# A change to a kernel

A Trainium2 kernel in raw Bass. Each change is traced through the code before it is run; then its result is given, and at the end why.

## The inputs

From the reference program:

~~~python
D_MODEL = 1024
BATCH = 1
SEQ = 512
DEPTH = 2
DEC_BATCH = 8
DEC_SEQ = 4
PAST_LEN = 2048
PAGE_SIZE = 128
N_MIXERS = 2
N_NSA = (DEPTH + 1) // 2
N_GDN = DEPTH // 2
MEM_LEN = 256
HEAD_DIM = 64
NSA_HEADS = 12
NSA_KV_HEADS = 2
NSA_GROUP = NSA_HEADS // NSA_KV_HEADS
NSA_WIDTH = NSA_HEADS * HEAD_DIM
NSA_KV_COLS = NSA_KV_HEADS * HEAD_DIM
CMP_STRIDE = 16
CMP_BLOCK = 2 * CMP_STRIDE
CMP_HIDDEN = 128
SLC_BLOCK = 64
SLC_TOPN = 16
WINDOW = 512
SLC_QBLOCK = 64
WIN_QBLOCK = 128
GDN_HEADS = 6
GDN_DK = 128
GDN_DV = 128
GDN_WIDTH = GDN_HEADS * GDN_DV
GDN_CONV = 4
GDN_CONV_CH = 2 * GDN_HEADS * GDN_DK + GDN_HEADS * GDN_DV
GDN_CHUNK = 64
XA_HEADS = 4
XA_DIM = 64
XA_WIDTH = XA_HEADS * XA_DIM
MIX_WIDTH = NSA_WIDTH + XA_WIDTH
NSA_MIX_IN = NSA_WIDTH + 6 * NSA_KV_COLS + 3 * NSA_HEADS
NSA_IN = NSA_MIX_IN + XA_WIDTH
GDN_MIX_IN = GDN_CONV_CH + GDN_WIDTH + 2 * GDN_HEADS
GDN_IN = GDN_MIX_IN + XA_WIDTH
D_FF = 4 * D_MODEL
NORM_EPS = 1e-6
L2_EPS = 1e-6
NEG_INF = -1e30
~~~

The reference program's inputs, by name, type and shape:

~~~text
x_prompt: float32 [1, 512, 1024]
x_sample: float32 [8, 4, 1024]
mem_prompt: float32 [1, 256, 1024]
cache_nsa_kv: float32 [160, 128, 1, 4, 2, 64]
cache_nsa_win: float32 [8, 1, 512, 2, 2, 64]
state_gdn_s: float32 [8, 1, 6, 128, 128]
state_gdn_conv: float32 [8, 1, 3, 2304]
cache_mem_kv: float32 [8, 2, 256, 2, 4, 64]
page_table: int32 [8, 16]
norm_mix_g: float32 [2, 1024]
norm_mem_g: float32 [2, 1024]
w_mem_kv: float32 [2, 1024, 512]
nsa_w_in: float32 [1, 1024, 1828]
cmp_pe_k: float32 [1, 32, 64]
cmp_w1_k: float32 [1, 32, 64, 128]
cmp_w2_k: float32 [1, 128, 64]
cmp_pe_v: float32 [1, 32, 64]
cmp_w1_v: float32 [1, 32, 64, 128]
cmp_w2_v: float32 [1, 128, 64]
gdn_w_in: float32 [1, 1024, 3340]
gdn_conv_w: float32 [1, 4, 2304]
gdn_a_log: float32 [1, 6]
gdn_dt_bias: float32 [1, 6]
gdn_norm_g: float32 [1, 128]
w_out: float32 [2, 1024, 1024]
norm_ffn_g: float32 [2, 1024]
w_up: float32 [2, 1024, 4096]
w_down: float32 [2, 4096, 1024]
final_norm_g: float32 [1024]
~~~

## The kernel

This version passes the check below. Parts that the changes do not touch are left out, as marked.

~~~python
from contextlib import ExitStack
import numpy as np
import concourse.bass as bass
from concourse import mybir
F32 = mybir.dt.float32
I32 = mybir.dt.int32
ALU = mybir.AluOpType
ACT = mybir.ActivationFunctionType
AX = mybir.AxisListType
P = 128
D = 1024
KT = D // P
TP, NS, DT = 512, 8, 4
TS = NS * DT
TT_ = TP + TS
HALF = TT_ // 2
MEM = 256
NKV, NG, HD = 2, 6, 64
NPAGE, PAGE = 16, 128
PAST = NPAGE * PAGE
NPHYS = (NS * NPAGE * 5 + 3) // 4
# ... lines 22 to 27 left out
GH = 6
EPS = 1e-6
NEG = -1e30
FFT = 4 * D // P
NSA_T, GDN_T = 15, 27
# ... lines 33 to 35 left out
GQ, GK, GV, GZ, XQ1, BA = 0, 6, 12, 18, 24, 26
class Table:
    def __init__(self, *parts):
        self.at, self.size = {}, 0
        for name, *shape in parts:
            n = int(np.prod(shape))
            self.at[name] = (self.size, tuple(shape))
            self.size += n
COMMON = Table(("ident", P), ("ones", P), ("g_mix", 2, KT), ("g_mem", 2, KT), ("g_ffn", 2, KT), ("g_fin", KT),
               ("pe", 2, 16), ("w2", 2, HD), ("conv_w", 18, 4), ("g_o", 1), ("a_log", GH), ("dt_bias", GH),
               ("eps", 1), ("one", 1), ("onecol", 47))
# ... lines 47 to 54 stand in the diff
    names = "abcd"[:len(shape)]
    return ap.rearrange(f"p ({' '.join(names)}) -> p {' '.join(names)}", **dict(zip(names[1:], shape[1:])))
class Arena:
    def __init__(self, t, lo, hi):
        self.t, self.lo, self.hi = t, lo, hi
    def take(self, *shape, rows=P):
        n = int(np.prod(shape))
        assert self.lo + n <= self.hi, (self.lo, n, self.hi)
        ap = self.t[0:rows, self.lo:self.lo + n]
        self.lo += n
        return view(ap, *shape)
# ... lines 66 to 70 left out
        self.eng, self.sem, self.n = eng, sem, 0
# ... lines 72 to 75 left out
def bcast(ap, *shape):
    while len(ap.shape) < len(shape):
        ap = ap.unsqueeze(len(ap.shape))
    return ap.to_broadcast(list(shape))
def build(nc, x_in, mem_in, w_in, common_in, prompt_in, sample_in, gdn_in, pages_in, win_in, mcache_in, conv_in,
          state_in, table_in, y_out, kv_out, win_out, conv_out_p, conv_out_s, state_out_p, state_out_s, mem_out):
    with ExitStack() as ctx:
        sem = lambda name: ctx.enter_context(nc.semaphore(name))
        TOTAL = 53060
        sbuf = ctx.enter_context(nc.sbuf_tensor("sbuf", [P, TOTAL], F32))
        pages_sb = ctx.enter_context(nc.sbuf_tensor("page_table", [1, NS * NPAGE], I32))
        psum = ctx.enter_context(nc.psum_tensor("psum", [P, 8, 512], F32))
        bank = lambda b: psum[:, b, :]
# ... lines 89 to 92 left out
        _, C = top.table(COMMON)
# ... lines 94 to 105 left out
        mixT = hT
# ... lines 107 to 134 left out
        CX = NKV * TP // 16 + 2
# ... lines 136 to 183 left out
        u = view(sbuf[:, pj0 + 8192 - FFT * TT_:pj0 + 8192], FFT, TT_)
        a = big()
        gproj = a.take(GDN_T, TT_)
        gdn_b = a
# ... lines 188 to 194 stand in the diff
        spl = a.take(5, GH)
        nea = a.take(GH)
        small_end = a.lo
        mkv[1] = a.take(1024)
# ... lines 199 to 202 left out
        a = rest()
        sacc, stmp = a.take(18, NS, DT), a.take(18, NS, DT)
        cacc = gdn_b.take(2, TP)
        rinv = rstd[:, 0:HALF]
# ... lines 207 to 222 stand in the diff
        in_cmp = [sem(f"in_cmp{s}") for s in range(2)]
        in_pages = [sem(f"in_pages{s}") for s in range(2)]
        in_mcache, in_mkv1, in_conv = sem("in_mcache"), sem("in_mkv1"), sem("in_conv")
        in_state = [sem(f"in_state{i}") for i in range(3)]
# ... lines 227 to 229 left out
        mem_sq, mem_ss, mem_std, memn_ready, memkv_ready = map(sem, ("mem_sq", "mem_ss", "mem_std", "memn_ready",
# ... lines 231 to 235 left out
        sq_ready, sq_used, ss_done, std_ready, h_ready = map(sem, ("sq_ready", "sq_used", "ss_done", "std_ready",
                                                                   "h_ready"))
        xs_ready, xm_ready, xp_ready, xt_done, xpt_ready, xo_done, mix_mem = map(
            sem, ("xs_ready", "xm_ready", "xp_ready", "xt_done", "xpt_ready", "xo_done", "mix_mem"))
# ... lines 240 to 245 left out
        pt_done, pt_ready, po_done, prompt_done = map(sem, ("pt_done", "pt_ready", "po_done", "prompt_done"))
# ... lines 247 to 249 left out
        qb_ready, vnew_done, vnew_ready, sc_done, cmax_ready, cexp_ready, cp_ready, imp_done = map(
            sem, ("qb_ready", "vnew_done", "vnew_ready", "sc_done", "cmax_ready", "cexp_ready", "cp_ready",
                  "imp_done"))
        smax_ready, sexp_ready, sp_ready, spt_done, spt_ready, so_done, seq_done = map(
            sem, ("smax_ready", "sexp_ready", "sp_ready", "spt_done", "spt_ready", "so_done", "seq_done"))
# ... lines 255 to 273 stand in the diff
        wbase, obase, src, free_at = {}, {}, [], []
        w = o = n_src = 0
        for name, n in GEMMS:
# ... lines 277 to 295 left out
        ident, ones = C["ident"], C["ones"]
        block = ctx.enter_context(nc.Block())
        @block.sync
        def _(sp):
# ... lines 300 to 326 left out
            def sequence(s):
                at = [sp.value_load(pages_sb[0:1, s * NPAGE + p:s * NPAGE + p + 1], min_val=0, max_val=NPHYS - 1)
# ... lines 329 to 348 left out
            sp.wait_ge(mix_mem, 5)
# ... lines 350 to 366 left out
            for h in range(GH):
                if h == 0:
                    sp.wait_ge(conv_done, 19)
                    sp.wait_ge(mix_mem, 10)
# ... lines 371 to 373 left out
                sp.dma_start(sg[h % 3], state_in[h]).then_inc(in_state[h % 3], 16)
# ... lines 375 to 377 left out
        def _(pool):
# ... lines 379 to 390 left out
            pool.wait_ge(sup_done, 8)
            pool.dma_start(state_out_p, st_p).then_inc(stored, 16)
            for h in range(GH):
                pool.wait_ge(snew_ready, h + 1)
                pool.dma_start(state_out_s[h], sg[h % 3]).then_inc(state_stored[h % 3], 16)
# ... lines 396 to 403 left out
            for b in range(3):
                pool.wait_ge(state_stored[b], 16 * (GH // 3))
        ident, ones = C["ident"], C["ones"]
# ... lines 407 to 410 left out
        def compress_prompt(pe):
# ... lines 412 to 415 left out
            for kind in range(2):
                for half in range(2):
                    at = CX * (2 * kind + half)
# ... lines 419 to 593 left out
        def dve_nsa_prompt(dve, own):
            tt, ts, stt = dve.tensor_tensor, dve.tensor_scalar, dve.scalar_tensor_tensor
# ... lines 596 to 740 left out
        def hidden_units(act, s, sums, kvc):
# ... lines 742 to 749 left out
            f(vc[:, s % 2, :], kvc[0:NCB, P:2 * P], ACT.Copy).then_inc(kvc_ready, 1)
# ... lines 751 to 755 left out
        def act_nsa_sample(act, own):
# ... lines 757 to 769 left out
            for s in range(NS):
# ... lines 771 to 774 left out
                f(grt, bank(7)[0:ROWS, 256:292], ACT.Copy).then_inc(vnew_ready, 1)
                act.wait_ge(cmax_ready, s + 1)
                cmp_ = low[:, S_CMP:S_CMP + NCB]
                f(cmp_, cmp_, ACT.Exp, bias=stl[:, 0:1], accum_out=stl[:, 1:2]).then_inc(cexp_ready, 1)
                w = low[:, S_WIN:S_WIN + WIN + DT]
                act.wait_ge(wmax_ready, s + 1)
                f(w, w, ACT.Exp, bias=stl[:, 4:5], accum_out=stl[:, 6:7]).then_inc(wexp_ready, 1)
                act.wait_ge(spt_done, 4 * s + 1)
                f(pts[:, 16:20, :].rearrange("p j r -> p (j r)"), bank(3)[:, 0:4 * ROWS], ACT.Copy)
                f(ptn[:, 1, :], bank(3)[0:DT, 4 * ROWS:5 * ROWS], ACT.Copy).then_inc(spt_ready, 1)
# ... lines 785 to 795 left out
                f(ptn[:, 0, :], bank(4)[0:DT, 64:128], ACT.Copy).then_inc(spt_ready, 1)
                if s < NS - 1:
                    hidden(s + 1)
        def dve_nsa_sample(dve, own):
# ... lines 800 to 815 left out
            for s in range(NS):
# ... lines 817 to 838 left out
                tt(ssc[:, 0:PAST2], banks(0, 2), ST["b_slc"], ALU.add).then_inc(slc_biased, 1)
# ... lines 840 to 880 left out
        CHUNKS = [(P, slice(P * i, P * (i + 1)), 3, 3) for i in range(4)] + [(TS, slice(TP, TT_), 1, 0)]
        HALVES = ((0, 3), (3, 6))
        BA_, BB, BC, BD = (3, 4), (5, 6), (0, 1), (2, 7)
# ... lines 884 to 895 left out
        def spread_rows(pe, first, tiles, turn):
            pe.wait_ge(cn_rec, turn)
            for c in range(tiles):
                if c >= 2:
                    pe.wait_ge(cn_ready, first + c - 1)
# ... lines 901 to 906 left out
        def pe_gdn(pe):
            mm = pe.matmul
            n = [Inverse(), Inverse()]
            pe.wait_ge(mix_mem, 10)
            for j in range(4):
# ... lines 912 to 951 stand in the diff
                        last = pe.transpose(bank(BB[x])[0:R, y], qd[0:R, h, 0:R], ident[0:R, 0:R])
                    last.then_inc(tr_done, 1)
                sub = lambda t: (lambda h: t[0:R, h, 0:R])
                for x in range(2):
                    n[x].dve += 1
                for k in range(squares):
# ... lines 958 to 963 stand in the diff
                        n[x].act += 1
                        n[x].dve += 1
                        if not k:
                            pe.wait_ge(tr_ready, 2 * ci + x + 1)
                        pe.wait_ge(inv_act[x], n[x].act)
                        product(x, BC, sub(pw), sub(tt_), R, R).then_inc(inv_pe[x], 1)
                for x in range(2 if merges else 0):
                    pe.wait_ge(inv_dve[x], n[x].dve)
                    h0, h1 = HALVES[x]
# ... lines 973 to 976 left out
                for k in range(merges):
                    for x in range(2):
                        if k:
                            pe.wait_ge(inv_dve[x], n[x].dve)
                        product(x, BA_, sub(pw), sub(tt_), R, R).then_inc(inv_pe[x], 1)
                    for x in range(2):
                        n[x].act += 1
                        pe.wait_ge(inv_act[x], n[x].act)
                        if k:
                            n[x].dve += 1
                            pe.wait_ge(inv_dve[x], n[x].dve)
# ... lines 988 to 992 left out
                for x in range(2):
                    pe.wait_ge(inv_dve[x], n[x].dve)
                    pe.wait_ge(vb_ready, 2 * ci + x + 1)
                    product(x, BD, lambda h: kbg[0:R, h, :], sub(tt_), R).then_inc(wt_done, 1)
                if R == P:
                    for x, (h0, h1) in enumerate(HALVES):
                        pe.wait_ge(nwt_ready, 2 * ci + x + 1)
                        for h in range(h0, h1):
                            o = bank(BA_[x])[:, P * (h - h0):P * (h - h0 + 1)]
# ... lines 1002 to 1007 stand in the diff
                            o = bank(BB[x])[:, P * (h - h0):P * (h - h0 + 1)]
                            mm(o, st_p[:, h, :], qg[:, h, :], start=True, stop=False)
                            last = mm(o, vnw[:, h, :], qt_[:, h, :], start=False, stop=True)
# ... lines 1011 to 1034 stand in the diff
                    if h:
                        pe.wait_ge(snew_ready, h)
                    for b in range(2):
                        last = mm(bank(6 + b), kdec[0:R, h, :], vx[:, 4 * b:4 * b + 4, :], start=True, stop=True)
                    last.then_inc(snew_mm, 1)
# ... lines 1040 to 1044 left out
            pe.wait_ge(oc_ready, 9)
            pe.wait_ge(snew_ready, GH)
            row_sums(pe, 12, 6)
            spread_rows(pe, 12, 6, 2)
            pe.wait_ge(cn_ready, 18)
# ... lines 1050 to 1054 left out
        def row_roots(act, first, tiles, scale):
            act.wait_ge(cn_ss, first + tiles)
            act.activation(rinv[0:2 * tiles, :], bank(7)[0:2 * tiles, 0:HALF], ACT.Sqrt,
                           bias=C["eps"][0:2 * tiles, :], scale=scale).then_inc(cn_std, 1)
        def act_gdn(act, own):
            f = act.activation
            n = [Inverse(), Inverse()]
            act.wait_ge(gate_pre, 1)
            f(beta, ban[:, :, 0:GH], ACT.Sigmoid)
# ... lines 1064 to 1085 stand in the diff
                    return f(dst[0:rows, h0:h1, 0:width], view(bank(pair[x])[0:rows, 0:width * (h1 - h0)], h1 - h0, width),
                             ACT.Copy, scale=scale)
                for k in range(squares):
                    for x in range(2):
                        n[x].pe += 1 if k == squares - 1 else 2
                        act.wait_ge(inv_pe[x], n[x].pe)
                        out(x, pw, BA_, R, R).then_inc(inv_act[x], 1)
                        n[x].pe += 1
                for x in range(2 if merges else 0):
                    n[x].pe += 1
                    act.wait_ge(inv_pe[x], n[x].pe)
                    out(x, tn, BB, R, R).then_inc(inv_act[x], 1)
                for k in range(merges):
                    for x in range(2):
                        n[x].pe += 1
                        act.wait_ge(inv_pe[x], n[x].pe)
                        out(x, zz, BA_, R, R).then_inc(inv_act[x], 1)
                        n[x].pe += 1
                for x in range(2):
                    act.wait_ge(wt_done, 2 * ci + x + 1)
                    out(x, nwt, BD, R, scale=-1.0).then_inc(nwt_ready, 1)
                if R == P:
                    for x in range(2):
                        act.wait_ge(vn_done, 2 * ci + x + 1)
                        out(x, vnw, BA_, P).then_inc(vn_ready, 1)
# ... lines 1111 to 1122 stand in the diff
        def dve_convolution(dve, own):
            tt, ts, stt = dve.tensor_tensor, dve.tensor_scalar, dve.scalar_tensor_tensor
            w = C["conv_w"]
            done = evac_base["gdn_in"]
# ... lines 1127 to 1151 left out
        def row_reciprocals(dve, rows, turn):
            dve.wait_ge(cn_std, turn)
            dve.reciprocal(rinv[0:rows, :], rinv[0:rows, :]).then_inc(cn_rec, 1)
        def dve_gdn(dve, own):
            tt, ts, stt = dve.tensor_tensor, dve.tensor_scalar, dve.scalar_tensor_tensor
            n = [Inverse(), Inverse()]
            own(dve.memset(ban, 0.0))
            dve.wait_ge(ba_done, 1)
            dve.tensor_copy(ban[:, 0:4, :], view(bank(6)[:, 0:64], 4, 16)[:, :, 0:12])
            own(dve.tensor_copy(ban[0:TS, 4, :], bank(6)[0:TS, 64:76]))
            a_ = ban[:, :, GH:2 * GH]
# ... lines 1163 to 1170 stand in the diff
                stt(out=x, in0=x, scalar=P ** -0.5 if c < GK else 1.0, in1=both(c % 2), op0=ALU.mult,
# ... lines 1172 to 1225 stand in the diff
                    if k < squares - 1:
                        for x in range(2):
                            n[x].pe += 2
                            dve.wait_ge(inv_pe[x], n[x].pe)
                            dve.tensor_copy(half(pwt, x), from_bank(BB, x))
                    for x in range(2):
                        n[x].pe += 1 if k < squares - 1 else 2
                        dve.wait_ge(inv_pe[x], n[x].pe)
                        dve.wait_ge(inv_dve[x], n[x].dve)
                        if k == squares - 1 and merges:
# ... lines 1236 to 1242 stand in the diff
                        dve.wait_ge(inv_dve[x], n[x].dve)
                        if k < merges - 1:
                            tt(half(pw, x), half(bm, x), heads(GC["off"][:, k + 1, :], 3), ALU.mult)
                        add(tt_, BC, x).then_inc(inv_dve[x], 1)
                        n[x].dve += 1
                        if k < merges - 1:
# ... lines 1249 to 1276 stand in the diff
                dve.wait_ge(cn_bc, 12 + c + 1)
                x = halves_of(mixT[:, c, :])
                own(stt(out=x, in0=x, scalar=C["g_o"], in1=both(c % 2), op0=ALU.mult, op1=ALU.mult))
                tt(mixT[:, c, :], mixT[:, c, :], gproj[:, GZ + c, :], ALU.mult).then_inc(cn_ready, 1)
        @block.tensor
        def _(pe):
            mm = pe.matmul
            def square_sums(n, k, at=None):
                at = k if at is None else at
                pe.wait_ge(sq_ready, at + n * KT + 1)
# ... lines 1287 to 1290 left out
            def gemm(name, ktiles, rhs, inputs=None, norm=None):
# ... lines 1292 to 1294 left out
                def tile(i, j, t):
# ... lines 1296 to 1299 left out
                    for k in range(ktiles):
# ... lines 1301 to 1304 left out
                        if ktiles == KT:
                            lhs = view(ring[slot], KT, 256)[:, k, P * (j % 2):P * (j % 2 + 1)]
                        else:
                            lhs = view(ring[slot], 16, P)[:, k % 16, :]
# ... lines 1309 to 1354 left out
            def memory_attention(l):
# ... lines 1356 to 1383 left out
                def values(n):
# ... lines 1385 to 1393 left out
                    if n:
                        pe.wait_ge(mix_mem, 5 * l + n)
# ... lines 1396 to 1448 left out
        def _(act):
# ... lines 1450 to 1481 left out
            def up_out(l):
                with act.Fori(0, 16) as i:
                    for j in range(2):
                        dst = u[:, bass.ds(2 * i + j, 1), :].rearrange("p a n -> p (a n)")
# ... lines 1486 to 1503 left out
            def memory_attention(l):
                b = mb[l]
                def exps(n):
                    heads = 4 if n < 4 else 1
# ... lines 1508 to 1515 left out
                def turned(n):
# ... lines 1517 to 1521 left out
                    heads = 4 if n < 4 else 1
# ... lines 1523 to 1552 left out
            for b in range(3):
                act.wait_ge(state_stored[b], 16 * (GH // 3))
# ... lines 1555 to 1557 left out
        def _(dve):
            own = Chain(dve, chain_dve)
            tt, ts, stt = dve.tensor_tensor, dve.tensor_scalar, dve.scalar_tensor_tensor
# ... lines 1561 to 1566 left out
            def residual(name):
                for t in range(8):
                    dve.wait_ge(pe_out, obase[name] + t + 1)
                    x = halves_of(xT[:, t, :])
                    tt(x, x, both(t % 2), ALU.add).then_inc(dve_out, 1)
# ... lines 1572 to 1578 left out
            def memory_attention(l):
# ... lines 1580 to 1583 left out
                for hp in range(2):
                    for hh in range(2):
                        r = slice(64 * hh, 64 * hh + 64)
                        dst = b["qm"][r, :].rearrange("p (s c) -> p s c", s=NS)
                        at = P * hp + 8 * hp + 4 * hh
# ... lines 1589 to 1592 left out
                def maxima(n):
                    heads, st = unit(n)
# ... lines 1595 to 1597 left out
                    ts(st[:, 0:heads], st[:, 0:heads], -HD ** -0.5, None, ALU.mult).then_inc(xmax_ready, 1)
                def scaled(n):
                    heads, st = unit(n)
# ... lines 1601 to 1603 left out
                    tt(sm, sm, bcast(st[:, 8:8 + heads], P, heads, MEM), ALU.mult).then_inc(xp_ready, 1)
                def output(n):
                    dve.wait_ge(xo_done, 5 * l + n + 1)
                    if n < 4:
                        dve.tensor_copy(mixT[:, 6:8, P * n:P * (n + 1)], view(bank(6)[:, 0:2 * P], 2, P))\
                           .then_inc(mix_mem, 1)
                    else:
# ... lines 1611 to 1616 left out
                        last.then_inc(mix_mem, 1)
# ... lines 1618 to 1650 left out
def constants():
# ... lines 1652 to 1670 left out
    def rows(a):
        return np.concatenate([a.astype(f), np.zeros((P - a.shape[0],) + a.shape[1:], f)])
# ... lines 1673 to 1679 left out
    c["same"] = np.tile(rows((kv[:, None] == kv) & (t[:, None] == t) & real[:, None]), (1, 2))
# ... lines 1681 to 1684 left out
    own = ar(NSLC // 2)[None] + NSLC // 2 * (ar(P)[:, None] // ROWS)
    c["lower"] = (ar(1, NSLC - 1)[None, None] < own[:, :, None]).astype(f)
    c["drop"] = np.where((own == 0) | (own == NSLC - 1), 0, NEG).astype(f)
    i, j = ar(P)[:, None], ar(P)[None]
    c["cum"] = (i <= j).astype(f)
# ... lines 1690 to 1699 stand in the diff
    out = [np.ascontiguousarray(np.asarray(parts[k], np.float32).reshape(P, -1)) for k in tb.at]
    assert [a.shape[1] for a in out] == [int(np.prod(s)) for _, s in tb.at.values()], [a.shape for a in out]
    return np.concatenate(out, 1)
def kernel(**inputs):
# ... lines 1704 to 1708 left out
    cols = lambda x: x.T.reshape(KT, P, -1).transpose(1, 0, 2)
# ... lines 1710 to 1725 left out
    heads = lambda x: x.reshape(-1, NKV, NG, HD).transpose(0, 2, 1, 3).reshape(x.shape[0], -1)
# ... lines 1727 to 1779 left out
    return tuple(np.ascontiguousarray(x) for x in res)
~~~

## The check

Each version is built for the chip and then run in the instruction-level simulator with its race detector on. The run must end, and the outputs must be finite and agree with the reference within bounds. A version can fail by a data race, a semaphore race, a deadlock, NaN or inf, wrong values, a read of memory that it has not written, or a refusal by the build. The simulator fills memory that was never written with NaN and refuses most reads of bytes that still belong to an earlier tile.

## Change 1, to the kernel above

~~~diff
--- before.py
+++ after.py
@@ -47,8 +47,8 @@
 PROMPT_T = Table(("dist", TP), ("cdist", 4, NCP), ("cvis", 4), ("nslope", 12))
 SAMPLE_T = Table(("b_slc", PAST // 2), ("b_win", WIN), ("b_cmp", NCB), ("b_new", DT), ("same", P), ("pick", NS, ROWS),
                  ("head", 36), ("lower", NSLC // 2, NSLC - 2), ("drop", NSLC // 2))
-GDN_TB = Table(("cum", P), ("cum_s", TS), ("all_s", TS), ("mask", P), ("mask_s", TS), ("strict", P), ("strict_s", TS),
-               ("diag", P), ("off", 3, P), ("seq", NS))
+GDN_TB = Table(("cum", P), ("cum_s", TS), ("all_s", TS), ("mask", P), ("mask_s", TS), ("diag", P), ("diag_t", P),
+               ("off", 3, P), ("seq", NS))
 def view(ap, *shape):
     if len(shape) < 2:
         return ap
@@ -188,7 +188,6 @@
         mcache[1] = view(sbuf[:, pj0:pj0 + 8192], NS, 1024)
         a = free()
         gdn_ap, GC = a.table(GDN_TB)
-        sst1 = a.take(1)
         ban = a.take(5, 12)
         beta = a.take(5, GH)
         gat = a.take(5, GH)
@@ -207,16 +206,17 @@
         a = Arena(sbuf, small_end, TOTAL)
         cw = lambda a: a.take(GH, P)
         ug, dec, egr, bm, qt_, kbg, kdec, vb, pw = [cw(a) for _ in range(9)]
-        gcn = a.take(2, 8)
-        egc, bex, kde = a.take(GH), a.take(GH), a.take(GH)
+        gcn, egc, bex, kde, egt = [a.take(5, GH) for _ in range(5)]
         sg = [view(cacc.rearrange("p a n -> p (a n)"), NS, P), None, a.take(NS, P)]
         a = pj()
         a.hi = pj0 + 8192
         pwt, tt_, nwt, qg, st_p = [cw(a) for _ in range(5)]
-        wm = a.take(GH, NS * (TS + DT))
+        vnw = a.take(GH, P)
+        wq = a.take(2, NS * (2 * TS + DT))
+        vo = a.take(2, P, rows=2 * TS)
         vx = a.take(NS, P, rows=TS)
         sg[1] = a.take(NS, P)
-        qd, tn, vnw, zz = pw, nwt, dec, pwt
+        qd, tn, zz = vnw, nwt, pwt
         in_common, in_x, in_mem, in_table = sem("in_common"), sem("in_x"), sem("in_mem"), sem("in_table")
         in_prompt_t, in_sample_t, in_gdn_t = sem("in_prompt_t"), sem("in_sample_t"), sem("in_gdn_t")
         in_panel = [sem(f"in_panel{s}") for s in range(4)]
@@ -255,19 +255,20 @@
         wmax_ready, wexp_ready, slc_biased = map(sem, ("wmax_ready", "wexp_ready", "slc_biased"))
         win_stored = [sem("win_stored0"), sem("win_stored1")]
         conv_acc, conv_done, couts_ready, conv_stored = map(sem, ("conv_acc", "conv_done", "couts_ready", "conv_stored"))
-        ba_done, ban_ready, gate_pre, gat_ready = map(sem, ("ba_done", "ban_ready", "gate_pre", "gat_ready"))
+        ba_done, gate_pre, gat_ready = map(sem, ("ba_done", "gate_pre", "gat_ready"))
         cn_sq, cn_ss, cn_std, cn_rec, cn_bc, cn_ready = map(sem, ("cn_sq", "cn_ss", "cn_std", "cn_rec", "cn_bc",
                                                                   "cn_ready"))
-        bex_ready, kv_done, vb_ready = map(sem, ("bex_ready", "kv_done", "vb_ready"))
-        qs_done, qs_read = sem("qs_done"), sem("qs_read")
+        kv_done, vb_ready, gates_ready = map(sem, ("kv_done", "vb_ready", "gates_ready"))
+        gt_done, gexp_pre, gexp_ready, bexp_ready, qt_ready = map(sem, ("gt_done", "gexp_pre", "gexp_ready", "bexp_ready",
+                                                                   "qt_ready"))
         ug_ready, gc_done, gc_ready, dexp_ready, kq_done, bm_ready, tr_done, tr_ready, trd_ready = map(
             sem, ("ug_ready", "gc_done", "gc_ready", "dexp_ready", "kq_done", "bm_ready", "tr_done",
                   "tr_ready", "trd_ready"))
         inv_pe, inv_act, inv_dve = [[sem(f"inv_{e}{x}") for x in range(2)] for e in ("pe", "act", "dve")]
         wt_done, nwt_ready, vn_done, vn_ready, oc_done, oc_ready, sup_mm, sup_done = map(
             sem, ("wt_done", "nwt_ready", "vn_done", "vn_ready", "oc_done", "oc_ready", "sup_mm", "sup_done"))
-        wm_ready, vx_ready, snew_mm, snew_ready, vns_done, vns_ready = map(
-            sem, ("wm_ready", "vx_ready", "snew_mm", "snew_ready", "vns_done", "vns_ready"))
+        wq_ready, vx_ready, snew_mm, snew_ready, vns_done, vns_ready = map(
+            sem, ("wq_ready", "vx_ready", "snew_mm", "snew_ready", "vns_done", "vns_ready"))
         GEMMS = [("mem", 4), ("nsa_in", 8), ("w1", 2), ("window", 1), ("out0", 4), ("up0", 16), ("down0", 16),
                  ("gdn_in", 14), ("out1", 4), ("up1", 16), ("down1", 16)]
         TILES = dict(mem=4, nsa_in=NSA_T, out0=8, up0=32, down0=8, gdn_in=GDN_T, out1=8, up1=32, down1=8)
@@ -912,40 +913,46 @@
                 pe.transpose(bank(6)[:, 16 * j:16 * j + 12], gproj[0:12, BA, P * j:P * (j + 1)], ident[0:12, 0:12])
             pe.transpose(bank(6)[0:TS, 64:76], gproj[0:12, BA, TP:TT_], ident[0:12, 0:12]).then_inc(ba_done, 1)
             spread_rows(pe, 0, 12, 1)
-            pe.wait_ge(ban_ready, 1)
             pe.wait_ge(cn_ready, 12)
+            pe.wait_ge(gates_ready, 1)
+            mm(bank(6)[:, 0:24], GC["cum"], gat[:, 0:4, :], start=True, stop=True)
+            mm(bank(6)[:, 32:56], ones, gat[:, 0:4, :], start=True, stop=True)
+            mm(bank(6)[0:TS, 24:30], GC["cum_s"][0:TS, :], gat[0:TS, 4, :], start=True, stop=True)
+            mm(bank(6)[0:TS, 56:62], GC["all_s"][0:TS, :], gat[0:TS, 4, :], start=True, stop=True).then_inc(gt_done, 1)
+            pe.wait_ge(gexp_pre, 1)
+            def product(x, pair, lhs, rhs, width, rows=P):
+                h0, h1 = HALVES[x]
+                for h in range(h0, h1):
+                    last = mm(bank(pair[x])[0:rows, width * (h - h0):width * (h - h0 + 1)], lhs(h), rhs(h),
+                              start=True, stop=True)
+                return last
+            def running_sums(ci):
+                R = CHUNKS[ci][0]
+                pe.wait_ge(ug_ready, ci + 1)
+                pe.wait_ge(nwt_ready, 2 * ci)
+                for x, (h0, h1) in enumerate(HALVES):
+                    last = mm(bank(BD[x])[:, 0:R * (h1 - h0)], ones[0:R, :], ug[0:R, h0:h1, 0:R], start=True, stop=True)
+                last.then_inc(gc_done, 1)
+            running_sums(0)
             for ci, (R, cols, squares, merges) in enumerate(CHUNKS):
-                U, ALL = (GC["cum"], ones) if R == P else (GC["cum_s"], GC["all_s"])
-                if ci:
-                    pe.wait_ge(oc_ready, 2 * ci)
-                    pe.wait_ge(sup_done, 2 * ci)
-                pe.wait_ge(ug_ready, ci + 1)
-                mm(bank(0)[0:R, 0:GH], U[0:R, 0:R], gat[0:R, ci, :], start=True, stop=True)
-                mm(bank(0)[0:R, 8:8 + GH], ALL[0:R, 0:R], gat[0:R, ci, :], start=True, stop=True)
-                for x, (h0, h1) in enumerate(HALVES):
-                    last = mm(bank(1 + x)[:, 0:R * (h1 - h0)], ones[0:R, :], ug[0:R, h0:h1, 0:R], start=True, stop=True)
-                last.then_inc(gc_done, 1)
-                def product(x, pair, lhs, rhs, width, rows=P):
-                    h0, h1 = HALVES[x]
-                    for h in range(h0, h1):
-                        last = mm(bank(pair[x])[0:rows, width * (h - h0):width * (h - h0 + 1)], lhs(h), rhs(h),
-                                  start=True, stop=True)
-                    return last
                 kT = lambda h: gproj[:, GK + h, cols]
                 qT = lambda h: gproj[:, GQ + h, cols]
+                pe.wait_ge(vn_ready, 2 * ci)
                 for x in range(2):
                     product(x, BA_, kT, kT, R, R)
-                    last = product(x, BB, qT, kT, R, R)
-                last.then_inc(kq_done, 1)
+                pe.wait_ge(oc_ready, 2 * ci)
+                for x in range(2):
+                    product(x, BB, qT, kT, R, R).then_inc(kq_done, 1)
+                pe.wait_ge(sup_done, 2 * ci)
                 pe.wait_ge(dexp_ready, ci + 1)
                 for x, (h0, h1) in enumerate(HALVES):
                     for h in range(h0, h1):
                         y = slice(P * (h - h0), P * (h - h0 + 1))
                         pe.transpose(bank(BC[x])[0:R, y], kT(h), ident)
                         last = pe.transpose(bank(BD[x])[0:R, y], gproj[:, GV + h, cols], ident)
-                last.then_inc(kv_done, 1)
-                pe.wait_ge(bm_ready, ci + 1)
+                    last.then_inc(kv_done, 1)
                 for x, (h0, h1) in enumerate(HALVES):
+                    pe.wait_ge(bm_ready, 2 * ci + x + 1)
                     for h in range(h0, h1):
                         y = slice(R * (h - h0), R * (h - h0 + 1))
                         pe.transpose(bank(BA_[x])[0:R, y], bm[0:R, h, 0:R], ident[0:R, 0:R])
@@ -958,6 +965,8 @@
                     for x in range(2):
                         pe.wait_ge(inv_dve[x], n[x].dve)
                         product(x, BA_, sub(pwt), sub(pw), R, R).then_inc(inv_pe[x], 1)
+                        if not k:
+                            pe.wait_ge(qt_ready, 2 * ci + x + 1)
                         if k < squares - 1:
                             product(x, BB, sub(pw), sub(pwt), R, R).then_inc(inv_pe[x], 1)
                     for x in range(2):
@@ -1002,6 +1011,7 @@
                             mm(o, tt_[:, h, :], vb[:, h, :], start=True, stop=False)
                             last = mm(o, nwt[:, h, :], st_p[:, h, :], start=False, stop=True)
                         last.then_inc(vn_done, 1)
+                    running_sums(ci + 1)
                     for x, (h0, h1) in enumerate(HALVES):
                         pe.wait_ge(vn_ready, 2 * ci + x + 1)
                         for h in range(h0, h1):
@@ -1011,24 +1021,19 @@
                         last.then_inc(oc_done, 1)
                         product(x, BC, lambda h: kdec[:, h, :], lambda h: vnw[:, h, :], P).then_inc(sup_mm, 1)
                     continue
-                pe.wait_ge(wm_ready, 1)
-                pe.wait_ge(nwt_ready, 2 * ci + 2)
                 def from_state(h):
-                    s0 = sg[h % 3]
                     pe.wait_ge(in_state[h % 3], 16 * (h // 3 + 1))
-                    v = bank(3 + h % 2)[0:R, 0:P]
-                    mm(v, tt_[0:R, h, 0:R], vb[0:R, h, :], start=True, stop=False)
+                    pe.wait_ge(wq_ready, h + 1)
+                    v = bank(3 + h % 2)[0:2 * TS, 0:P]
                     for s in range(NS):
-                        last = mm(v, wm[:, h, TS * s:TS * (s + 1)], s0[:, s, :], start=False, stop=s == NS - 1)
-                    last.then_inc(vns_done, 1)
-                    o = bank(5)[:, TS * h:TS * (h + 1)]
-                    for s in range(NS):
-                        last = mm(o[:, DT * s:DT * (s + 1)], s0[:, s, :], qg[:, h, DT * s:DT * (s + 1)], start=True,
-                                  stop=True)
-                    last.then_inc(qs_done, 1)
+                        mm(v, wq[:, h % 2, 2 * TS * s:2 * TS * (s + 1)], sg[h % 3][:, s, :], start=s == 0, stop=False,
+                           skip_group_check=True)
+                    mm(v[0:TS, :], tt_[0:R, h, 0:R], vb[0:R, h, :], start=False, stop=True, skip_group_check=True)\
+                        .then_inc(vns_done, 1)
                 def from_new_values(h):
                     pe.wait_ge(vns_ready, h + 1)
-                    last = mm(bank(2)[:, TS * h:TS * (h + 1)], vnw[0:R, h, :], qt_[0:R, h, 0:R], start=True, stop=True)
+                    last = mm(bank(5)[:, TS * h:TS * (h + 1)], vo[:, h % 2, :], qt_[0:2 * TS, h, 0:TS],
+                              start=True, stop=True)
                     if h == GH - 1:
                         last.then_inc(oc_done, 1)
                     pe.wait_ge(vx_ready, h + 1)
@@ -1064,22 +1069,26 @@
             own(f(nea, C["a_log"], ACT.Exp))
             own(f(spl, spl, ACT.Exp, scale=-1.0))
             f(spl, spl, ACT.Ln, bias=C["one"]).then_inc(gat_ready, 1)
-            for ci, (R, cols, squares, merges) in enumerate(CHUNKS):
+            act.wait_ge(gexp_pre, 1)
+            for t in (kde, egt):
+                f(t, t, ACT.Exp)
+            f(egc, gcn, ACT.Exp).then_inc(gexp_ready, 1)
+            def decays(ci):
+                R = CHUNKS[ci][0]
                 act.wait_ge(gc_ready, ci + 1)
                 f(dec[0:R, :, 0:R], dec[0:R, :, 0:R], ACT.Exp, scale=-1.0)
-                f(kde[0:R, :], kde[0:R, :], ACT.Exp)
-                f(egc[0:R, :], gcn[0:R, 0, 0:GH], ACT.Exp)
                 for x, (h0, h1) in enumerate(HALVES):
-                    last = f(egr[:, h0:h1, 0:R], view(bank(1 + x)[:, 0:R * (h1 - h0)], h1 - h0, R), ACT.Exp)
+                    last = f(egr[:, h0:h1, 0:R], view(bank(BD[x])[:, 0:R * (h1 - h0)], h1 - h0, R), ACT.Exp)
                 last.then_inc(dexp_ready, 1)
-                act.wait_ge(kv_done, ci + 1)
-                act.wait_ge(bex_ready, ci + 1)
-                act.wait_ge(dexp_ready, ci + 1)
+            decays(0)
+            act.wait_ge(bexp_ready, 1)
+            for ci, (R, cols, squares, merges) in enumerate(CHUNKS):
                 for x, (h0, h1) in enumerate(HALVES):
+                    act.wait_ge(kv_done, 2 * ci + x + 1)
                     for h in range(h0, h1):
                         y = bank(BC[x])[0:R, P * (h - h0):P * (h - h0 + 1)]
-                        f(kbg[0:R, h, :], y, ACT.Copy, scale=bex[0:R, h:h + 1])
-                        last = f(kdec[0:R, h, :], y, ACT.Copy, scale=kde[0:R, h:h + 1])
+                        f(kbg[0:R, h, :], y, ACT.Copy, scale=bex[0:R, ci, h:h + 1])
+                        last = f(kdec[0:R, h, :], y, ACT.Copy, scale=kde[0:R, ci, h:h + 1])
                     last.then_inc(tr_ready, 1)
                 def out(x, dst, pair, width, rows=P, scale=1.0):
                     h0, h1 = HALVES[x]
@@ -1111,12 +1120,16 @@
                     for x in range(2):
                         act.wait_ge(oc_done, 2 * ci + x + 1)
                         out(x, mixT[:, :, cols], BB, P).then_inc(oc_ready, 1)
+                        if not x:
+                            decays(ci + 1)
                     continue
                 for h in range(GH):
                     act.wait_ge(vns_done, h + 1)
-                    f(vnw[0:R, h, :], bank(3 + h % 2)[0:R, 0:P], ACT.Copy).then_inc(vns_ready, 1)
-                act.wait_ge(qs_done, GH)
-                f(mixT[:, 0:GH, cols], view(bank(5)[:, 0:GH * TS], GH, TS), ACT.Copy).then_inc(qs_read, 1)
+                    if h >= 2:
+                        act.wait_ge(snew_mm, h - 1)
+                    f(vo[:, h % 2, :], bank(3 + h % 2)[0:2 * TS, 0:P], ACT.Copy).then_inc(vns_ready, 1)
+                act.wait_ge(oc_done, 9)
+                f(mixT[:, 0:GH, cols], view(bank(5)[:, 0:GH * TS], GH, TS), ACT.Copy).then_inc(oc_ready, 1)
             act.wait_ge(oc_ready, 9)
             column_squares(act, 12, 6, lambda c: mixT[:, c, :])
             row_roots(act, 12, 6, 1.0 / P)
@@ -1163,8 +1176,6 @@
             own(tt(a_, a_, C["dt_bias"].unsqueeze(1).to_broadcast([P, 5, GH]), ALU.add))
             own(ts(gat, a_, 0.0, None, ALU.max))
             stt(out=spl, in0=a_, scalar=-1.0, in1=a_, op0=ALU.mult, op1=ALU.max).then_inc(gate_pre, 1)
-            dve.wait_ge(gate_pre, 1)
-            dve.tensor_copy(sst1, C["one"]).then_inc(ban_ready, 1)
             for c in range(12):
                 dve.wait_ge(cn_bc, c + 1)
                 x = halves_of(gproj[:, c, :])
@@ -1172,54 +1183,69 @@
                     op1=ALU.mult).then_inc(cn_ready, 1)
             dve.wait_ge(gat_ready, 1)
             own(tt(gat, gat, spl, ALU.add))
-            own(stt(out=gat, in0=gat, scalar=-1.0, in1=nea.unsqueeze(1).to_broadcast([P, 5, GH]), op0=ALU.mult,
-                    op1=ALU.mult))
-            dve.wait_ge(cn_ready, 12)
+            stt(out=gat, in0=gat, scalar=-1.0, in1=nea.unsqueeze(1).to_broadcast([P, 5, GH]), op0=ALU.mult,
+                op1=ALU.mult).then_inc(gates_ready, 1)
+            dve.wait_ge(gates_ready, 1)
             dve.wait_ge(in_gdn_t, 16)
             dve.wait_ge(conv_stored, 32)
+            dve.wait_ge(mix_mem, 10)
+            def decay_rows(ci):
+                R, U = CHUNKS[ci][0], GC["cum" if ci < 4 else "cum_s"]
+                tt(ug[0:R, :, 0:R], U[0:R, 0:R].unsqueeze(1).to_broadcast([R, GH, R]),
+                   bcast(gat[0:R, ci, :], R, GH, R), ALU.mult).then_inc(ug_ready, 1)
+            decay_rows(0)
             own(dve.memset(st_p, 0.0))
-            own(dve.memset(wm, 0.0))
+            dve.memset(wq, 0.0)
+            own(dve.memset(gcn, 0.0))
+            own(dve.memset(egt, 0.0))
+            dve.wait_ge(gt_done, 1)
+            for dst, at in ((gcn, 0), (egt, 32)):
+                dve.tensor_copy(dst[:, 0:4, :], view(bank(6)[:, at:at + 24], 4, GH))
+                last = dve.tensor_copy(dst[0:TS, 4, :], bank(6)[0:TS, at + 24:at + 30])
+            own(last)
+            tt(kde, egt, gcn, ALU.subtract).then_inc(gexp_pre, 1)
+            def exponents(ci):
+                R, MASK = CHUNKS[ci][0], GC["mask" if ci < 4 else "mask_s"]
+                dve.wait_ge(gc_done, ci + 1)
+                for x, (h0, h1) in enumerate(HALVES):
+                    for h in range(h0, h1):
+                        last = stt(out=dec[0:R, h, 0:R], in0=bank(BD[x])[0:R, R * (h - h0):R * (h - h0 + 1)],
+                                   scalar=gcn[0:R, ci, h:h + 1], in1=MASK[0:R, 0:R], op0=ALU.subtract,
+                                   op1=ALU.subtract)
+                last.then_inc(gc_ready, 1)
+            exponents(0)
+            dve.wait_ge(gexp_ready, 1)
+            tt(bex, beta, egc, ALU.mult).then_inc(bexp_ready, 1)
             for ci, (R, cols, squares, merges) in enumerate(CHUNKS):
-                U, MASK, STRICT = (GC["cum"], GC["mask"], GC["strict"]) if R == P else \
-                    (GC["cum_s"], GC["mask_s"], GC["strict_s"])
-                heads = lambda t, k=GH: t[0:R, 0:R].unsqueeze(1).to_broadcast([R, k, R])
-                bt, sub = beta[0:R, ci, :], (lambda t: t[0:R, :, 0:R])
+                heads = lambda t, k=3: t[0:R, 0:R].unsqueeze(1).to_broadcast([R, k, R])
+                bt = beta[0:R, ci, :]
                 half = lambda t, x: t[0:R, HALVES[x][0]:HALVES[x][1], 0:R]
                 from_bank = lambda pair, x, width=R: view(bank(pair[x])[0:R, 0:3 * width], 3, width)
-                tt(sub(ug), heads(U), bcast(gat[0:R, ci, :], R, GH, R), ALU.mult).then_inc(ug_ready, 1)
-                dve.wait_ge(gc_done, ci + 1)
-                own(dve.tensor_copy(gcn[0:R, :, 0:GH], view(bank(0)[0:R, 0:16], 2, 8)[:, :, 0:GH]))
-                tt(kde[0:R, :], gcn[0:R, 1, 0:GH], gcn[0:R, 0, 0:GH], ALU.subtract)
+                dve.wait_ge(dexp_ready, ci + 1)
+                dve.wait_ge(kq_done, 2 * ci + 2)
                 for x, (h0, h1) in enumerate(HALVES):
                     for h in range(h0, h1):
-                        last = stt(out=dec[0:R, h, 0:R], in0=bank(1 + x)[0:R, R * (h - h0):R * (h - h0 + 1)],
-                                   scalar=gcn[0:R, 0, h:h + 1], in1=MASK[0:R, 0:R], op0=ALU.subtract, op1=ALU.subtract)
-                last.then_inc(gc_ready, 1)
-                dve.wait_ge(dexp_ready, ci + 1)
-                tt(bex[0:R, :], bt, egc[0:R, :], ALU.mult).then_inc(bex_ready, 1)
-                dve.wait_ge(kq_done, ci + 1)
-                for x, (h0, h1) in enumerate(HALVES):
-                    for h in range(h0, h1):
-                        last = stt(out=bm[0:R, h, 0:R], in0=bank(BA_[x])[0:R, R * (h - h0):R * (h - h0 + 1)],
-                                   scalar=bt[:, h:h + 1], in1=dec[0:R, h, 0:R], op0=ALU.mult, op1=ALU.mult)
-                    tt(half(qd, x), from_bank(BB, x), half(dec, x), ALU.mult)
-                own(last)
-                tt(sub(bm), sub(bm), heads(STRICT), ALU.mult).then_inc(bm_ready, 1)
-                tt(qg[:, :, 0:R], gproj[:, GQ:GQ + GH, cols], egr[:, :, 0:R], ALU.mult)
-                dve.wait_ge(kv_done, ci + 1)
-                for x, (h0, h1) in enumerate(HALVES):
+                        stt(out=bm[0:R, h, 0:R], in0=bank(BA_[x])[0:R, R * (h - h0):R * (h - h0 + 1)],
+                            scalar=bt[:, h:h + 1], in1=dec[0:R, h, 0:R], op0=ALU.mult, op1=ALU.mult)
+                    tt(half(qd, x), from_bank(BB, x), half(dec, x), ALU.mult).then_inc(bm_ready, 1)
+                for x in range(2):
+                    dve.wait_ge(bm_ready, 2 * ci + x + 1)
+                    tt(half(pw, x), half(bm, x), heads(GC["diag"]), ALU.mult)
+                for x in range(2):
+                    dve.wait_ge(tr_done, 2 * ci + x + 1)
+                    own(tt(half(pwt, x), from_bank(BA_, x), heads(GC["diag_t"]), ALU.mult))
+                    tt(half(tt_, x), half(pwt, x), heads(ident), ALU.add).then_inc(inv_dve[x], 1)
+                    n[x].dve += 1
+                    dve.tensor_copy(half(qt_, x), from_bank(BB, x)).then_inc(qt_ready, 1)
+                def beta_values(x):
+                    dve.wait_ge(kv_done, 2 * ci + x + 1)
+                    h0, h1 = HALVES[x]
                     for h in range(h0, h1):
                         last = ts(vb[0:R, h, :], bank(BD[x])[0:R, P * (h - h0):P * (h - h0 + 1)], bt[:, h:h + 1],
                                   None, ALU.mult)
                     last.then_inc(vb_ready, 1)
-                dve.wait_ge(bm_ready, ci + 1)
-                for x in range(2):
-                    dve.wait_ge(tr_done, 2 * ci + x + 1)
-                    own(tt(half(pwt, x), from_bank(BA_, x), heads(GC["diag"], 3), ALU.mult))
-                    tt(half(pw, x), half(bm, x), heads(GC["diag"], 3), ALU.mult)
-                    dve.tensor_copy(half(qt_, x), from_bank(BB, x))
-                    tt(half(tt_, x), half(pwt, x), heads(ident, 3), ALU.add).then_inc(inv_dve[x], 1)
-                    n[x].dve += 1
+                def decayed_queries():
+                    return tt(qg[:, :, 0:R], gproj[:, GQ:GQ + GH, cols], egr[:, :, 0:R], ALU.mult)
                 def add(t, pair, x):
                     return tt(half(t, x), half(t, x), from_bank(pair, x), ALU.add)
                 for k in range(squares):
@@ -1236,7 +1262,17 @@
                             tt(half(pw, x), half(bm, x), heads(GC["off"][:, 0, :], 3), ALU.mult)
                         add(tt_, BC, x).then_inc(inv_dve[x], 1)
                         n[x].dve += 1
+                    if k < squares - 1:
+                        beta_values(k)
+                if not merges:
+                    beta_values(0)
+                    beta_values(1)
+                    own(decayed_queries())
+                else:
+                    decayed_queries()
                 for k in range(merges):
+                    if k == 1:
+                        decay_rows(ci + 1)
                     for x in range(2):
                         n[x].pe += 2 if k else 3
                         dve.wait_ge(inv_pe[x], n[x].pe)
@@ -1249,28 +1285,36 @@
                             add(tn, BB, x).then_inc(inv_dve[x], 1)
                             n[x].dve += 1
                 if R == P:
+                    exponents(ci + 1)
                     for x, (h0, h1) in enumerate(HALVES):
                         dve.wait_ge(sup_mm, 2 * ci + x + 1)
                         for h in range(h0, h1):
-                            last = stt(out=st_p[:, h, :], in0=st_p[:, h, :], scalar=egr[:, h, P - 1:P],
+                            last = stt(out=st_p[:, h, :], in0=st_p[:, h, :], scalar=egt[:, ci, h:h + 1],
                                        in1=bank(BC[x])[:, P * (h - h0):P * (h - h0 + 1)], op0=ALU.mult, op1=ALU.add)
                         last.then_inc(sup_done, 1)
                     continue
+                dve.tensor_copy(qt_[TS:2 * TS, :, 0:TS], ident[TS:2 * TS, TS:2 * TS].unsqueeze(1)
+                                .to_broadcast([TS, GH, TS]))
                 dve.wait_ge(nwt_ready, 2 * ci + 2)
-                dve.tensor_copy(wm.rearrange("p h (s c) -> p h s c", s=NS)[:, :, :, 0:DT],
-                                nwt[:, :, 0:TS].rearrange("p h (s t) -> p h s t", s=NS)).then_inc(wm_ready, 1)
+                def state_rows(h):
+                    if h >= 2:
+                        dve.wait_ge(vns_done, h - 1)
+                    frames = wq[:, h % 2, :].rearrange("p (s c) -> p s c", s=NS)
+                    for at, t in ((0, nwt), (TS, qg)):
+                        last = dve.tensor_copy(frames[:, :, at:at + DT], t[:, h, 0:TS].rearrange("p (s t) -> p s t", s=NS))
+                    last.then_inc(wq_ready, 1)
+                state_rows(0)
+                state_rows(1)
                 for h in range(GH):
                     dve.wait_ge(vns_ready, h + 1)
-                    tt(vx, vnw[0:R, h, :].unsqueeze(1).to_broadcast([R, NS, P]), bcast(GC["seq"][0:R, :], R, NS, P),
+                    tt(vx, vo[0:TS, h % 2, :].unsqueeze(1).to_broadcast([R, NS, P]), bcast(GC["seq"][0:R, :], R, NS, P),
                        ALU.mult).then_inc(vx_ready, 1)
-                    dve.wait_ge(snew_mm, h + 1)
+                    if h + 2 < GH:
+                        state_rows(h + 2)
                     egl = egr[:, h, 0:TS].rearrange("p (s t) -> p s t", t=DT)[:, :, DT - 1]
                     own(tt(sg[h % 3], sg[h % 3], bcast(egl, P, NS, P), ALU.mult))
+                    dve.wait_ge(snew_mm, h + 1)
                     tt(sg[h % 3], sg[h % 3], view(banks(6, 2), NS, P), ALU.add).then_inc(snew_ready, 1)
-                dve.wait_ge(qs_read, 1)
-                dve.wait_ge(oc_done, 9)
-                tt(mixT[:, 0:GH, cols], mixT[:, 0:GH, cols], view(bank(2)[:, 0:GH * TS], GH, TS), ALU.add)\
-                    .then_inc(oc_ready, 1)
             row_reciprocals(dve, 12, 2)
             dve.wait_ge(conv_done, 20)
             for c in range(6):
@@ -1690,10 +1734,11 @@
     si, sj = ar(TS)[:, None], ar(TS)[None]
     same = si // DT == sj // DT
     c["cum_s"], c["all_s"] = rows(same & (si <= sj)), rows(same)
-    c["mask"], c["strict"] = np.where(j <= i, 0, NEG).astype(f), np.where(j < i, -1, 0).astype(f)
-    c["mask_s"], c["strict_s"] = rows(np.where(same & (sj <= si), 0, NEG)), rows(np.where(same & (sj < si), -1, 0))
-    c["diag"] = (i // 16 == j // 16).astype(f)
-    c["off"] = np.stack([(i // (2 * m) == j // (2 * m)) & (i // m > j // m) for m in (16, 32, 64)], 1).astype(f)
+    c["mask"] = np.where(j <= i, 0, NEG).astype(f)
+    c["mask_s"] = rows(np.where(same & (sj <= si), 0, NEG))
+    c["diag"] = -((i // 16 == j // 16) & (j < i)).astype(f)
+    c["diag_t"] = c["diag"].T
+    c["off"] = -np.stack([(i // (2 * m) == j // (2 * m)) & (i // m > j // m) for m in (16, 32, 64)], 1).astype(f)
     c["seq"] = rows(si // DT == ar(NS)[None])
     return c
 def pack(tb, parts):
~~~

### Trace

1. Hunks in order.
 - GDN_TB drops `strict`, `strict_s` and adds `diag_t`; `sst1` goes.
 - `gcn, egc, bex, kde, egt` become [5, GH]; `wm` becomes `wq`, with new `vo` and a separate `vnw`; `qd` now aliases `vnw`.
 - Semaphores: `ban_ready`, `bex_ready`, `qs_done`, `qs_read`, `wm_ready` go; `gates_ready`, `gt_done`, `gexp_pre`, `gexp_ready`, `bexp_ready`, `qt_ready`, `wq_ready` come.
 - PE: all gate sums go once into bank 6; `running_sums` uses BD = (2, 7); the waits are split per bank pair; the sample state uses `wq` and `vo`.
 - ACT: `decays(ci + 1)` moves into chunk ci; `vo` replaces `vnw` for the sample.
 - DVE: `decay_rows`, `exponents`, `beta_values`, `state_rows`. Constants: `diag` and `off` change sign, `diag_t` is new.

2. Space. The pj arena holds 6·768 + 2·544 + 2·128 + 1024 + 1024 = 8000 words against 8192. The other arena starts 33 words lower and grows by 150 − 34 = 116, a net +83 words. Its base lies in lines left out, so that total cannot be formed.

3. Signs and masks. Old `bm` carried −1 through `strict`; now `bm` is positive and `diag`, `diag_t`, `off` are negative. For the 32-row chunk `diag` has 16-blocks, wider than a sequence of 4, but `dec` is exp of a value lowered by `mask_s`, so it is 0 across sequences. `j < i` removes the diagonal. The algebra holds.

4. BD over a chunk, ci = 0. `running_sums(0)` waits `nwt_ready` 0 and `ug_ready` 1. DVE reads banks 2 and 7 after `gc_done` 1, ACT after `gc_ready` 1, and PE transposes into them after `dexp_ready` 1. DVE's `beta_values` reads them after `kv_done`, and the `kbg` product waits `vb_ready`. `running_sums(1)` waits `nwt_ready` 2, hence after ACT has emptied BD. The same holds for ci = 3 leading to 4. No two engines meet in these banks.

5. Is `egr` overwritten while `decayed_queries` of chunk ci still reads it? ACT's `decays(ci + 1)` waits `gc_ready` ci + 2, incremented by a later DVE instruction than the `qg` product. The state update now uses `egt[:, ci, h:h + 1]`, so it no longer needs `egr`. `dec` is rewritten by DVE itself, after its own waits on `bm_ready` have covered its reads. `ug` for ci + 1 is written at merge k = 1, after `gc_done` ci + 1 was waited on. Closed.

6. `qd` in `vnw`: chunk ci + 1 writes `qd` after DVE waited `sup_mm` 2ci + 2, which follows PE's last read of `vnw`. ACT writes `vnw` after `vn_done`, long after the transposes of `qd`. Closed.

7. Deadlock? PE in chunk 0 reaches `running_sums(1)` after the `vn_done` products. It needs `ug_ready` 2, issued by DVE inside the merges without needing that PE point. DVE's `exponents(1)` then waits `gc_done` 2, and ACT reaches `decays(1)` after `oc_done` 1, whose matmuls wait only `vn_ready` 1. No cycle.

8. Sample frames. A frame is 68 wide and PE reads windows of 64. Frame s begins at 68s = 64s + 4s, so its rows are 4s..4s+3 and 32+4s..32+4s+3; for s = 7 they end at 64. The neighbours' blocks start at 4s + 68 or end below 0. The `v` group starts at s = 0 over 64 rows and the last product adds to rows 0..31. With identity rows 32..63 in `qt_`, bank 5 receives both terms.

9. `vo` reuse: at h = 2 ACT waits `snew_mm` 1, after PE's read of slot 0 and, through `vx_ready` 1, after DVE's. `state_rows(2)` waits `vns_done` 1. `oc_done` reaches 8 + 1 = 9 and `oc_ready` likewise. `sg` is scaled after `vns_ready` h + 1, so PE's reads of it are over. Counts agree.

10. Gate sums on PE: `pe.wait_ge(cn_ready, 12)`, `pe.wait_ge(gates_ready, 1)`, then `mm(bank(6)[:, 0:24], GC["cum"], gat[:, 0:4, :], ...)`. Who orders the load of `GC` before this read? The loaded table signals `in_gdn_t`. DVE waits on it: `dve.wait_ge(in_gdn_t, 16)`.

11. That wait stands after the `stt(out=gat, ...)` with `.then_inc(gates_ready, 1)`. The increment that releases PE therefore precedes the DMA wait. Before the change PE's first use, `U[0:R, 0:R]`, followed `pe.wait_ge(ug_ready, ci + 1)`, and `ug_ready` was incremented after the DVE wait. Now `ug_ready` is first waited on inside `running_sums(0)`, after the four gate matmuls and after `gexp_pre`.

12. Could another wait supply the edge? `mix_mem` 10, `cn_rec`, `cn_ready` 12 and `gates_ready` all come from instructions before DVE's `in_gdn_t` wait. ACT's `gat_ready` follows `gate_pre`, also earlier. The printed `pe_gdn` body down to the matmul has no `in_gdn_t`. Of a DMA's own semaphore counts only the full one means that its data has landed, as the DMA page of the Trainium skill says. A wait by PE, or by something feeding it, in a left-out line could cover this; no printed line does.

13. The remaining bank 6 access: PE writes after `cn_ready` 12, DVE reads after `gt_done`, and PE waits `gexp_pre` before BB uses bank 6. `gcn` and `egt` rows past 32 of chunk 4 are memset first, so the exponentials read written bytes. No second fault here.

14. Weighing. Arithmetic, slots and counts close. The open place is PE's read of `GC["cum"]`, `cum_s` and `all_s`, which the table's DMA writes, with no printed order between them. The load may well land early in time, but nothing printed orders it, so the race detector is expected to report a data race in SBUF. A hidden earlier wait on `in_gdn_t` is the main way to a pass.

Verdict before the run: it fails with a data race (chance of passing: 30 in 100).

### Result

The version passed the check.

## Why change 1 passed

A near version failed with a data race:

~~~text
RaceCondition: Single-core race (core 0)
READ(sbuf) without proper synchronization with prior op WRITE(sbuf) which is DVE instruction #1269, but this READ is only synchronized with DVE instructions through #1268.
Prior Instruction I-11785 : DVE TensorTensor out=[dt.float32@sbuf_set+36190:[[53060, 128], [128, 6], [1, 32]]] in=[dt.float32@sbuf_set+18014:[[53060, 128], [544, 6], [1, 32]], dt.float32@sbuf_set+46440:[[53060, 128], [128, 6], [1, 32]]] op=AluOpType.mult 
Current Instruction I-11789 : DVE TensorCopy out=[dt.float32@sbuf_set+38526:[[53060, 128], [68, 8], [1, 4]]] in=[dt.float32@sbuf_set+36190:[[53060, 128], [1, 32]]]  update:S[wq_ready]++1
~~~

From that version to this one:

~~~diff
--- before.py
+++ after.py
@@ -1246,5 +1246,5 @@
                     last.then_inc(vb_ready, 1)
                 def decayed_queries():
-                    tt(qg[:, :, 0:R], gproj[:, GQ:GQ + GH, cols], egr[:, :, 0:R], ALU.mult)
+                    return tt(qg[:, :, 0:R], gproj[:, GQ:GQ + GH, cols], egr[:, :, 0:R], ALU.mult)
                 def add(t, pair, x):
                     return tt(half(t, x), half(t, x), from_bank(pair, x), ALU.add)
@@ -1268,5 +1268,7 @@
                     beta_values(0)
                     beta_values(1)
-                decayed_queries()
+                    own(decayed_queries())
+                else:
+                    decayed_queries()
                 for k in range(merges):
                     if k == 1:
~~~

The place that could most easily break is `qg` in the sample chunk, which did not need a DVE reader before. DVE writes it in `decayed_queries`, and `state_rows(0)` then copies it on the same engine through `(TS, qg)`.

The near version called `decayed_queries()` bare. The message names both ends: a TensorTensor multiply writing sbuf+36190, DVE instruction #1269, and a TensorCopy reading 36190 and incrementing `wq_ready`. Its output 38526 is column 32 (`TS`) of `wq`'s first frame. The read was ordered only through #1268. `dve.wait_ge(nwt_ready, 2 * ci + 2)` in between waits on ACT, and nothing in the message counts it as covering #1269.

The passing version returns the instruction and writes `own(decayed_queries())` where `not merges`, the only branch whose chunk has a DVE reader. The other chunks leave it bare. There PE reads `qg` after `inv_dve` waits, met by later DVE instructions.

The deciding rule is the checker's: a read needs a wait or an explicit drain that covers the write, also between two instructions of DVE. The VectorE page says the DRAIN does not make such a read safe. It also reports that one intervening DVE op removed staleness; the `qt_` copy stands between here, so harm on a chip is not shown.

In the older kernel only PE read `qg`.

The trace in hindsight. No step visited the DVE write and DVE read of `qg`. Step 5 looked at `decayed_queries` only for `egr`, and steps 8 and 9 checked the frames' geometry and the counts on `snew_mm`, `vns_done`, `oc_done` and `oc_ready`. Following `for at, t in ((0, nwt), (TS, qg))` back to its writer would have reached `own(decayed_queries())`, the line that closes this risk.

Steps 10 to 12 are right that `gates_ready` is incremented before `dve.wait_ge(in_gdn_t, 16)` and that no printed line orders PE's read of `GC["cum"]` after the load. The error is in step 14, which turned the missing printed edge into an expected race, although step 12 had said that a left-out line could supply it. The passing version shows no such race; what orders the load is not printed.

The other arithmetic recounts correctly: 8000 words in the pj arena, +83 in the other, and `oc_done` and `oc_ready` reaching 9.

To carry over. When a change makes an engine read a buffer that it also writes, and that earlier only another engine read, trace each such read to its write and find the wait that covers it. A wait on a third engine's semaphore does not count unless that engine's increment follows the write.
